# A change to a kernel

A Trainium2 kernel in raw Bass. Each change is traced through the code before it is run; then its result is given, and at the end why.

## The inputs

From the reference program:

~~~python
D_MODEL = 1024
BATCH = 1
SEQ = 256
DEPTH = 2
GRID_W = 64
CTX_LEN = 256
HEAD_DIM = 128
A_HEADS = 4
A_KV_HEADS = 2
B_HEADS = 4
B_KV_HEADS = 2
Q_WIDTH = (A_HEADS + B_HEADS) * HEAD_DIM
KV_WIDTH = 2 * (A_KV_HEADS + B_KV_HEADS) * HEAD_DIM
BLOCK = 128
WINDOW = 128
ROPE_THETA = 10000.0
FNET_GROUPS = 4
D_FF = 2816
CONV_W = 3
N_MOD = 6
N_ATTN_LAYERS = (DEPTH + 1) // 2
N_FOURIER_LAYERS = DEPTH // 2
EPS = 1e-6
F32 = jnp.float32
N_META = 16
DEEPNORM_ALPHA = (2 * DEPTH) ** 0.25
DEEPNORM_BETA = (8 * DEPTH) ** -0.25
LN_EPS = 1e-5
RG_WIDTH = 1344
RG_BLOCKS = 8
RG_BLOCK_W = RG_WIDTH // RG_BLOCKS
RG_CONV_W = 4
RG_C = 8.0
GLA_HEADS = 4
GLA_DK = D_MODEL // 2 // GLA_HEADS
GLA_DV = D_MODEL // GLA_HEADS
GLA_QK = GLA_HEADS * GLA_DK
GLA_VD = GLA_HEADS * GLA_DV
GLA_RANK = 16
GLA_TAU = 16.0
GLA_CHUNK = 64
GLA_PAD = (-N_META) % GLA_CHUNK
D_FF_2 = 3584
N_EXPERTS = 8
TOP_K = 2
N_REC = (DEPTH + 1) // 2
N_GLA = DEPTH // 2
_drawn_inputs = setup_inputs
def setup_inputs(seed=0):
    out = dict(first_inputs(seed))
    for name, value in second_inputs(seed + 1).items():
        if name != "x":
            out[name + "_2"] = value
    return out
def setup_inputs(seed=0):
    import zlib
    import numpy as np
    out = dict(_drawn_inputs(seed))
    spreads = {}
    factors = {'q_norm_g': 8.0,
     'k_norm_g': 8.0,
     'sink': 22.936,
     'ffn_conv_b': 3.286,
     'rg_b_gates_2': 7.722,
     'gla_b_gate_2': 35.6,
     'gla_norm_g_2': 8.0,
     'gla_w_gate_up_2': 8.0}
    for name, (base, spread) in spreads.items():
        noise = np.random.default_rng([zlib.crc32(name.encode()), seed]).standard_normal(out[name].shape)
        drawn = base * np.exp(spread * noise) if base else spread * noise
        out[name] = __import__('jax').numpy.asarray(drawn.astype(out[name].dtype))
    for name, factor in factors.items():
        out[name] = (out[name] * factor).astype(out[name].dtype)
    return out
~~~

## The kernel

This version passes the check below. Parts that the changes do not touch are left out, as marked.

~~~python
from contextlib import ExitStack
import numpy as np
import concourse.bass as bass
from concourse import mybir
F32 = mybir.dt.float32
I32 = mybir.dt.int32
F32R = mybir.dt.float32r
ACT = mybir.ActivationFunctionType
ALU = mybir.AluOpType
AX = mybir.AxisListType
P = 128
D = 1024
KT = D // P
SEQ, CTX, META = 256, 256, 16
# ... lines 15 to 30 left out
CHUNK = 4096
# ... lines 32 to 49 left out
    at = 0
# ... lines 51 to 61 left out
def _share(family, stages, **signals):
    for kind, times in signals.items():
        for n, stage in enumerate(stages):
# ... lines 65 to 72 left out
def block_program(nc, A, OUT, last=None):
    ctx = ExitStack()
    with ctx:
# ... lines 76 to 78 left out
        def sem(name):
            name = SHARED.get(name, (name, 0))[0]
            if name not in sems:
                sems[name] = ctx.enter_context(nc.semaphore(name))
            return sems[name]
        def at(name, value):
            return sem(name), value + SHARED.get(name, (name, 0))[1]
# ... lines 86 to 92 left out
        Y = sb("Y", [P, 2560])
        BIG = sb("BIG", [P, 8704])
        SCR = sb("SCR", [P, 3072])
# ... lines 96 to 99 left out
        MOD = sb("MOD", [P, 2, 48, 2])
        COEF = sb("COEF", [P, 2, 5, KT])
        SM = sb("SM", [P, 64])
        bank = [ctx.enter_context(nc.psum_tensor(f"bank{i}", [P, 512], F32)) for i in range(8)]
# ... lines 104 to 106 left out
        def view(buf, at, *dims):
            n = int(np.prod(dims))
            v = buf[:, at:at + n]
            if len(dims) == 2:
                return v.rearrange("p (a b) -> p a b", b=dims[1])
            if len(dims) == 3:
                return v.rearrange("p (a b c) -> p a b c", b=dims[1], c=dims[2])
            return v
# ... lines 115 to 120 left out
        def weights(name, n, rows, words, used, value):
            for c in range(n):
                slot, turn = len(plan) % RING, len(plan) // RING + 1
                where[name, c] = (slot, 16 * turn)
                plan.append((A[name][c, 0:rows, 0:words(c)], slot, rows, words(c), used, value(c)))
        def one(name, c, rows=P, words=lambda c: CHUNK, used=None, value=None):
            slot, turn = len(plan) % RING, len(plan) // RING + 1
            where[name, c] = (slot, 16 * turn)
            plan.append((A[name][c, 0:rows, 0:words(c)], slot, rows, words(c), used, value(c)))
        def down_words(c):
            return min(CHUNK, FF1T * KT * P - c * CHUNK)
        def rg_words(c):
            return min(6, 2 * RGN - 6 * c) * KT * RGT
        mod_jobs = [(0, c, v) for c in (1, 3) for v in range(2)] + [(0, c, 0) for c in range(4, 12)] + \
                   [(1, c, 0) for c in range(12)]
        mod_number = {job: n for n, job in enumerate(mod_jobs)}
        def mod_used(l):
            return lambda c: mod_number[l, c, 1 if l == 0 and c < 4 else 0] + 1
        for c in range(4):
            if c % 2 == 0:
                one("mod0", c, used="mod_direct", value=lambda c: c // 2 + 1)
            else:
                one("mod0", c, used="mod_sum", value=mod_used(0))
        weights("attn_in", 4, P, lambda c: CHUNK, "qkv_tile", lambda c: [4, 8, 12, 16][c])
        for c in range(4, 12):
            one("mod0", c, used="mod_sum", value=mod_used(0))
        weights("attn_out", 2, P, lambda c: CHUNK, "mix0_tile", lambda c: 4 * c + 4)
        split_first = {"ffn0": 0, "ffn1": FF1T, "ffn2": 2 * FF1T}
# ... lines 149 to 154 stand in the diff
                one("mod1", 6, used="mod_sum", value=mod_used(1))
# ... lines 156 to 162 stand in the diff
        plan_ffn(1)
        for name, c in [("rg_in", 0), ("rg_in", 1), ("rg_in", 2), ("rg_gates", 0), ("rg_gates", 1),
                        ("rg_in", 3), ("rg_in", 4), ("rg_in", 5)]:
            if name == "rg_in":
                one(name, c, words=rg_words, used="rg_proj", value=lambda c: min(2 * RGN, 6 * c + 6))
            else:
                one(name, c, rows=RGT, words=lambda c: 48 * RGT if c < 1 else 16 * RGT,
                    used="rg_gate", value=lambda c: 24 if c < 1 else 32)
        weights("rg_out", 4, RGT, lambda c: CHUNK, "mix2_tile", lambda c: 2 * c + 2)
        weights("ffn_in", FF2T // PAIRS, P, lambda c: CHUNK, "split_lo",
                lambda c: split_first["ffn2"] + PAIRS * (c + 1))
        weights("ffn_out", FF2T * KT // BLK, P, lambda c: CHUNK, "ffn2_down",
                lambda c: min(KT, (BLK * (c + 1) - 1) // FF2T + 1))
        for c, (used, value) in enumerate([("gla_proj", 4), ("gla_proj", 8), ("gla_v", 3), ("gla_v", 6),
                                           ("gla_r", 4), ("gla_r", 8)]):
            one("gla_in", c, used=used, value=lambda c, v=value: v)
        weights("gla_out", 2, P, lambda c: CHUNK, "mix3_tile", lambda c: 4 * c + 4)
        MOE0 = len(plan)
        stages = ["norm0", "attn", "ffn0", "norm1", "four", "ffn1", "rg", "ffn2", "gla", "moe"]
        stages = stages[:stages.index(last) + 1] if last else stages
        def on(s):
            return s in stages
        def take(pe, name, c):
            slot, value = where[name, c]
            pe.wait_ge(*at(f"weights_in{slot}", value))
# ... lines 188 to 222 left out
        def squares_act(act, p, src, T, after):
            name, value, each = after
            for j in range(KT):
                act.wait_ge(*at(name, value + each * j))
                nc.scalar.activation(view(SCR, 0, KT, T)[:, j, :], src[:, j, :], ACT.Square)\
# ... lines 228 to 233 left out
        def rms_act(act, p, src, T, after, shift, dst, out=None):
# ... lines 235 to 237 left out
        def root_act(act, p, T):
            act.wait_ge(*at(p + "_var", 1))
            st = STATC if p == "n0c" else STAT
            nc.scalar.activation(st[:, 1, 0:T], st[:, 0, 0:T], ACT.Sqrt).then_inc(sem(p + "_std"), 1)
        def out_act(act, norm, n, src, read):
            nc.scalar.activation(view(SCR, 0, KT, SEQ)[:, n, :], src, ACT.Square).then_inc(sem(norm + "_sq"), 1)
            nc.scalar.activation(view(Y, 0, KT, SEQ)[:, n, :], src, ACT.Copy).then_inc(sem(read), 1)
# ... lines 245 to 253 left out
        def rms_dve(dve, link, p, src, T, stat, scale, dst, add=None):
# ... lines 255 to 263 left out
        def scale_dve(dve, p, src, T, scale, dst, add=None):
# ... lines 265 to 277 left out
        def res_dve(dve, link, p, stat, l, g):
            yv = view(Y, 0, KT, SEQ)
# ... lines 280 to 283 left out
        def proj_pe(pe, name, p, rhs, T, banks, ready, norm=None):
            for n in range(KT):
# ... lines 286 to 296 left out
                if norm is not None and n >= 1:
                    square_pe(pe, norm, n - 1, T, bank[7])
            if norm is not None:
                square_pe(pe, norm, KT - 1, T, bank[7])
        def proj_act(act, p, banks, norm, early=None):
            for n in range(KT):
                act.wait_ge(*at(p + "_tile", n + 1))
                out_act(act, norm, n, bank[banks[n % len(banks)]][:, 0:SEQ], p + "_read")
                if n == KT // 2 and early is not None:
                    early()
            root_act(act, norm, SEQ)
# ... lines 308 to 328 left out
        def ln_act(act, p, cols, which):
            T = TOK - cols
            for h in range(4):
                act.wait_ge(*at(p + "_centred", h + 1))
                nc.scalar.activation(view(SCR, 0, KT, T)[:, 2 * h:2 * h + 2, :],
                                     X[:, 2 * h:2 * h + 2, cols:TOK], ACT.Square).then_inc(sem(p + "_sq"), 1)
            act.wait_ge(*at(p + "_var", 1))
            nc.scalar.activation(STAT[:, 1, 0:T], STAT[:, 0, 0:T], ACT.Sqrt).then_inc(sem(p + "_std"), 1)
# ... lines 337 to 342 left out
        def ln_dve(dve, link, p, cols, b=(0, 1)):
            T = TOK - cols
            dve.wait_ge(*at(p + "_mean", 1))
            mean = bank[b[0]][:, 0:T].unsqueeze(1).to_broadcast([P, 2, T])
# ... lines 347 to 356 left out
            rstd = STAT[:, 2, 0:T].unsqueeze(1).to_broadcast([P, 2, T])
# ... lines 358 to 363 left out
        def mod_sum(dve, l, c, v):
            n = mod_number[l, c, v]
            w = take(dve, f"mod{l}", c)
            acc = mod_acc(n)
            if n >= 2:
                dve.wait_ge(*at("mod_cols", n - 1))
            for k in range(KT):
                wk, ck, a = w[:, k * 512:(k + 1) * 512], par("cvec", 2 * k + v, 1), acc[k % 2]
                if k < 2:
                    nc.vector.tensor_scalar(a, wk, ck, None, ALU.mult).then_inc(sem("mod_part"), 1)
                else:
                    dve.wait_ge(*at("mod_part", KT * n + k - 1))
                    nc.vector.scalar_tensor_tensor(a, wk, ck, a, ALU.mult, ALU.add).then_inc(sem("mod_part"), 1)
            dve.wait_ge(*at("mod_part", KT * n + KT))
            nc.vector.tensor_tensor(acc[0], acc[0], acc[1], ALU.add).then_inc(sem("mod_sum"), 1)
        def mod_pe(pe, l, c, v):
            n = mod_number[l, c, v]
            pe.wait_ge(*at("mod_sum", n + 1))
            if n >= 1:
                pe.wait_ge(*at("mod_stored", n))
            for t in range(4):
                mm = nc.tensor.matmul(bank[6][:, t * P:(t + 1) * P], mod_acc(n)[0][:, t * P:(t + 1) * P],
                                      ONES[:, :], start=True, stop=True)
            mm.then_inc(sem("mod_cols"), 1)
        def mod_store(dve, l, c, v):
            n = mod_number[l, c, v]
            dve.wait_ge(*at("mod_cols", n + 1))
            nc.vector.tensor_tensor(MOD[:, l, 4 * c:4 * c + 4, v], view(bank[6], 0, 4, P)[:, :, 0],
                                    par("mod_b", 48 * l + 4 * c, 4), ALU.add).then_inc(sem("mod_stored"), 1)
        def direct_pe(pe, c):
            w = take(pe, "mod0", c)
# ... lines 395 to 406 stand in the diff
            dve.wait_ge(*at("mod_stored", n))
        def coef_dve(l, which, m, col, g, plus):
            return nc.vector.scalar_tensor_tensor(COEF[:, l, which, :], MOD[:, l, 8 * m:8 * m + 8, col],
                                                  plus, par("norm_g", (4 * l + g) * KT, KT),
                                                  ALU.add, ALU.mult)
        def shift(l, m, col=0):
            return lambda j: MOD[:, l, 8 * m + j, col:col + 1]
        STATC = view(Y, 0, 3, CTX)
        CTXB = view(BIG, 4096, KT, CTX)
        HCAT = view(HB, 0, KT, CTX + SEQ)
        H = view(HB, 0, KT, SEQ)
        QT = view(BIG, 0, HEADS, SEQ)
        KTT = view(BIG, 2048, 4, CTX + SEQ)
        VT = view(BIG, 4096, 4, 512)
        SQ = view(BIG, 6144, 4, 512)
        PROB = view(SCR, 0, 3, 512)
        ROPE = view(SCR, 1536, 2, SEQ)
        PROT = view(SCR, 2048, P)
        MASK = view(SCR, 2560, 2, SEQ)
        PT = view(Y, 0, 4, SEQ)
        OT = view(HB, 0, HEADS, SEQ)
        normed = [KTT[:, 0, :], KTT[:, 1, :], view(BIG, 0, 512), view(BIG, 512, 512)]
# ... lines 429 to 436 stand in the diff
            for n in range(4):
                for k in range(KT):
                    if n == 0:
                        pe.wait_ge(*at("n0c_out", k + 1))
                    mm = nc.tensor.matmul(bank[n][:, :], w[:, (n * KT + k) * P:(n * KT + k + 1) * P],
                                          HCAT[:, k, :], start=(k == 0), stop=(k == KT - 1))
                mm.then_inc(sem("qkv_tile"), 1)
            for n in range(HEADS):
                if n % 4 == 0:
                    w = take(pe, "attn_in", 1 + n // 4)
                if n >= 3:
                    pe.wait_ge(*at("qkv_read", n - 2))
                for k in range(KT):
                    b = (n % 4) * KT + k
                    mm = nc.tensor.matmul(q_bank[n][:, 0:SEQ], w[:, b * P:(b + 1) * P], HCAT[:, k, CTX:],
# ... lines 452 to 477 stand in the diff
                    pe.wait_ge(*at("probs", u - 2))
                s = bank[u % 3]
                kv = h // 2
                nc_last = nc.tensor.matmul(s[:, :], QT[:, h, q * P:(q + 1) * P], KTT[:, kv, :],
                                           start=True, stop=(h < 4))
                if h >= 4:
                    nc_last = nc.tensor.matmul(s[:, CTX:], IDENT[:, :], MASK[:, q, :], start=False, stop=True)
                nc_last.then_inc(sem("scores"), 1)
            def turn(u):
                pe.wait_ge(*at("probs_normed", u + 1))
                if u >= 2:
                    pe.wait_ge(*at("turned_read", u - 1))
                for t in range(4):
                    mm = nc.tensor.transpose(bank[3 + u % 2][:, t * P:(t + 1) * P],
                                             PROB[:, u % 3, t * P:(t + 1) * P], IDENT[:, :])
                mm.then_inc(sem("turned"), 1)
            def values(h):
                pe.wait_ge(*at("turned_read", 2 * h + 2))
                if h >= 1:
                    pe.wait_ge(*at("heads_read", h))
                col = (h // 2) * P
                for t in range(4):
                    mm = nc.tensor.matmul(bank[5][:, 0:SEQ], VT[:, t, col:col + P],
                                          view(Y, (h % 2) * 1024, 4, SEQ)[:, t, :],
                                          start=(t == 0), stop=(t == 3))
                mm.then_inc(sem("heads"), 1)
            pe.wait_ge(*at("qk_roped", 6))
            for u in range(2 * HEADS + 3):
                if u < 2 * HEADS:
                    scores(u)
                if u % 2 == 1 and u >= 3:
                    mod_pe(pe, 0, 4 + (u - 3) // 2, 0)
                if 2 <= u < 2 * HEADS + 2:
                    turn(u - 2)
                if u >= 4 and u % 2 == 0:
                    values(u // 2 - 2)
            proj_pe(pe, "attn_out", "mix0", OT, SEQ, [0, 1, 2, 3], lambda: pe.wait_ge(*at("heads_read", HEADS)),
                    "n0y")
        def attn_act(act, link):
            for n in range(4):
                act.wait_ge(*at("qkv_tile", n + 1))
                nc.scalar.activation(KTT[:, n, :], bank[n][:, :], ACT.Copy).then_inc(sem("qkv_read"), 1)
# ... lines 520 to 534 stand in the diff
                if u >= 3:
                    act.wait_ge(*at("turned", u - 2))
                nc.scalar.activation(PROB[:, u % 3, :], bank[u % 3][:, :], ACT.Exp, bias=SM[:, 16 + u:17 + u],
                                     scale=SCALE, accum_out=SM[:, 32 + u:33 + u]).then_inc(sem("probs"), 1)
                if h >= 4:
                    nc.scalar.activation(SM[:, 48 + u - 8:49 + u - 8], par("sink", h - 4, 1), ACT.Exp,
                                         bias=SM[:, 16 + u:17 + u]).then_inc(sem("sinks"), 1)
            def turned(u):
                h, q = u // 2, u % 2
                act.wait_ge(*at("turned", u + 1))
                if h >= 2 and q == 0:
                    act.wait_ge(*at("heads", h - 1))
                nc.scalar.activation(view(Y, (h % 2) * 1024, 4, SEQ)[:, :, q * P:(q + 1) * P],
                                     view(bank[3 + u % 2], 0, 4, P), ACT.Copy).then_inc(sem("turned_read"), 1)
            def head(h):
                act.wait_ge(*at("heads", h + 1))
                nc.scalar.activation(OT[:, h, :], bank[5][:, 0:SEQ], ACT.Copy).then_inc(sem("heads_read"), 1)
            for u in range(2 * HEADS + 3):
                if u < 2 * HEADS:
                    exps(u)
                if 2 <= u < 2 * HEADS + 2:
                    turned(u - 2)
                if u >= 4 and u % 2 == 0:
# ... lines 558 to 584 stand in the diff
                dve.wait_ge(*at("scores", u + 1))
                link(nc.vector.reduce_max(SM[:, u:u + 1], bank[u % 3][:, :], AX.X))
                if h >= 4:
                    nc.vector.tensor_scalar(SM[:, 16 + u:17 + u], SM[:, u:u + 1], -SCALE, SM[:, 52 + h:53 + h],
                                            ALU.mult, ALU.min).then_inc(sem("maxima"), 1)
                else:
                    nc.vector.tensor_scalar(SM[:, 16 + u:17 + u], SM[:, u:u + 1], -SCALE, None, ALU.mult)\
                        .then_inc(sem("maxima"), 1)
            def norms(u):
                h = u // 2
                dve.wait_ge(*at("probs", u + 1))
                total = SM[:, 32 + u:33 + u]
                if h >= 4:
                    dve.wait_ge(*at("sinks", u - 7))
                    link(nc.vector.tensor_tensor(total, total, SM[:, 48 + u - 8:49 + u - 8], ALU.add))
                link(nc.vector.reciprocal(total, total))
                nc.vector.tensor_scalar(PROB[:, u % 3, :], PROB[:, u % 3, :], total, None, ALU.mult)\
                    .then_inc(sem("probs_normed"), 1)
            for u in range(2 * HEADS + 1):
                if u < 2 * HEADS:
                    maxima(u)
                if u >= 1:
                    norms(u - 1)
                if u % 2 == 1:
                    mod_sum(dve, 0, 4 + u // 2, 0)
                    if u >= 3:
                        mod_store(dve, 0, 3 + u // 2, 0)
            mod_store(dve, 0, 11, 0)
            mod_stored(dve, 12)
            coef_dve(0, 2, 2, 0, 1, 0.0)
            coef_dve(0, 3, 4, 0, 2, 1.0)
            link(coef_dve(0, 4, 5, 0, 3, 0.0))
        def conv_bank(j):
            return bank[j % 4]
        UT = view(SCR, 0, 2, 2, SEQ)
        SG = view(SCR, 1024, 2, SEQ)
        ACTB = view(BIG, 0, FF1T, SEQ)
        def ffn_pe(pe, l):
            p = f"ffn{l}"
            for j in range(FF1T):
                if j >= 4:
                    pe.wait_ge(*at(p + "_conv", j - 3))
                pair_pe(pe, p, j, [conv_bank(j)[:, part * SEQ:(part + 1) * SEQ] for part in range(2)],
# ... lines 628 to 633 stand in the diff
                for k in range(FF1T):
                    b = n * FF1T + k
                    if b % BLK == 0:
                        w = take(pe, f"down{l}", b // BLK)
                    if n == 0:
                        pe.wait_ge(*at(p + "_act", k + 1))
                    b %= BLK
                    mm = nc.tensor.matmul(bank[4 + n % 2][:, 0:SEQ], w[:, b * P:(b + 1) * P], ACTB[:, k, :],
                                          start=(k == 0), stop=(k == FF1T - 1))
# ... lines 643 to 650 stand in the diff
            high(act, f"up{l}", p, 2, FF1T)
            for j in range(FF1T + 1):
                if j < FF1T:
                    act.wait_ge(*at(p + "_up", j + 1))
                    if j >= 2:
                        act.wait_ge(*at(p + "_act", j - 1))
                    for part in range(2):
                        f = part * FF1T + j
                        a = nc.scalar.activation(UT[:, j % 2, part, :], conv_bank(j)[:, part * SEQ:(part + 1) * SEQ],
                                                 ACT.Identity, bias=par(f"conv_b{l}", f, 1),
                                                 scale=par(f"conv_w{l}", 2 * FF1T + f, 1))
                    a.then_inc(sem(p + "_tap1"), 1)
                if j >= 1:
                    act.wait_ge(*at(p + "_conv", j))
                    nc.scalar.activation(SG[:, (j - 1) % 2, :], UT[:, (j - 1) % 2, 0, :], ACT.Silu)\
                        .then_inc(sem(p + "_silu"), 1)
                high(act, f"up{l}", p, j + SPLIT, FF1T)
            for n in range(KT):
                act.wait_ge(*at(p + "_down", n + 1))
                out_act(act, f"n{l}g", n, bank[4 + n % 2][:, 0:SEQ], p + "_read")
            root_act(act, f"n{l}g", SEQ)
        def ffn_dve(dve, l):
# ... lines 673 to 679 left out
                    nc.vector.scalar_tensor_tensor(t[:, 1:SEQ], u[:, 0:SEQ - 1], par(f"conv_w{l}", f, 1),
                                                   t[:, 1:SEQ], ALU.mult, ALU.add).then_inc(sem(p + "_tap0"), 1)
                for part in range(2):
                    f = part * FF1T + j
                    u = conv_bank(j)[:, part * SEQ:(part + 1) * SEQ]
                    t = UT[:, j % 2, part, :]
                    dve.wait_ge(*at(p + "_tap0", 2 * j + part + 1))
                    a = nc.vector.scalar_tensor_tensor(t[:, 0:SEQ - 1], u[:, 1:SEQ],
                                                       par(f"conv_w{l}", 4 * FF1T + f, 1),
                                                       t[:, 0:SEQ - 1], ALU.mult, ALU.add)
                a.then_inc(sem(p + "_conv"), 1)
            low(dve, f"up{l}", p, 2, FF1T)
            for j in range(FF1T):
                conv(j)
                low(dve, f"up{l}", p, j + SPLIT, FF1T)
                dve.wait_ge(*at(p + "_silu", j + 1))
                dve.wait_ge(*at(p + "_conv", j + 1))
                nc.vector.tensor_tensor(ACTB[:, j, :], SG[:, j % 2, :], UT[:, j % 2, 1, :], ALU.mult)\
                    .then_inc(sem(p + "_act"), 1)
                if l == 0 and j % 4 == 0:
                    c = j // 4
# ... lines 701 to 712 stand in the diff
        def four_pe(pe):
            pe.wait_ge(*at("dft_in", 32))
            for i in range(8):
                t, g = i // 4, i % 4
                pe.wait_ge(*at("n1x_out", 2 * g + 2 if t == 0 else KT))
                if i >= 4:
                    pe.wait_ge(*at("four_read", i - 3))
                for k in range(2):
                    mm = nc.tensor.matmul(bank[i % 4][:, :], H[:, 2 * g + k, t * P:(t + 1) * P], DFTD[:, k, :],
                                          start=(k == 0), stop=(k == 1))
                mm.then_inc(sem("four_ab"), 1)
            for f in range(KT):
                if f == 0:
                    pe.wait_ge(*at("four_read", 8))
                if f >= 2:
                    pe.wait_ge(*at("four_mixed", f - 1))
                g, half = f // 2, f % 2
                for i in range(4):
                    t, part = i // 2, i % 2
                    mm = nc.tensor.matmul(bank[4 + f % 2][:, 0:SEQ],
# ... lines 733 to 751 left out
        RW = view(Y, 0, RGN // 2, T2)
# ... lines 753 to 804 left out
        def rg_act(act):
# ... lines 806 to 813 left out
            for half in range(2):
# ... lines 815 to 838 left out
                nc.scalar.activation(RW[0:RGT, :, :], RW[0:RGT, :, :], ACT.Sqrt, scale=-1.0)\
# ... lines 840 to 950 left out
        GD, GE = (view(Y, GH * TOK * i, GH, TOK) for i in range(2))
        GO = view(Y, 0, KT, SEQ)
# ... lines 953 to 963 left out
        def at_chunk(v, i):
            return chunks(v)[:, :, i:i + 1].to_broadcast([P, GH * NCH, GCH])
# ... lines 966 to 1064 left out
        def gla_act(act):
# ... lines 1066 to 1116 left out
            for s in range(2):
                act.wait_ge(*at("gla_centred", 2 * s + 2))
                nc.scalar.activation(GSQ[:, 4 * s:4 * s + 4, :], GO[:, 4 * s:4 * s + 4, :], ACT.Square)\
                    .then_inc(sem("gla_sq"), 1)
            act.wait_ge(*at("gla_var", 2))
            nc.scalar.activation(flat(GST), flat(GST), ACT.Sqrt).then_inc(sem("gla_std"), 1)
# ... lines 1123 to 1129 left out
        def gla_dve(dve, link):
# ... lines 1131 to 1140 left out
            for i, (dst, src) in enumerate([(GQ1, GQ), (GK1, GK), (GQ, GQ), (GK, GK)]):
# ... lines 1142 to 1159 left out
            for h in range(GH):
                mean = bank[4 + h // 2][:, (h % 2) * SEQ:(h % 2 + 1) * SEQ].unsqueeze(1).to_broadcast([P, 2, SEQ])
# ... lines 1162 to 1181 left out
        YACC = view(Y, 0, KT, SEQ)
# ... lines 1183 to 1233 left out
        def moe_pe(pe):
# ... lines 1235 to 1274 left out
            with pe.Fori(0, n) as i:
# ... lines 1276 to 1286 left out
                for q, (kind, c) in enumerate(MOE_ORDER):
# ... lines 1288 to 1316 left out
        def moe_act(act):
# ... lines 1318 to 1328 left out
            def high(i, h):
                name, value, slot = arrival(i, h // 2)
                if h % 2 == 0:
                    act.wait_ge(*at(name, value))
# ... lines 1333 to 1341 left out
            with act.Fori(0, n) as i:
# ... lines 1343 to 1346 left out
                for q, (kind, c) in enumerate(MOE_ORDER):
# ... lines 1348 to 1366 left out
        def moe_pool(pool):
# ... lines 1368 to 1379 left out
            for q in range(4):
                nc.gpsimd.memset(view(Y, 512 * q, 512), 0.0).then_inc(sem("moe_added"), 1)
        def moe_dve(dve, link):
# ... lines 1383 to 1386 left out
            for t in range(2):
                le = LG[:, t, :].unsqueeze(2).to_broadcast([P, 8, 8])
                lj = LG[:, t, :].unsqueeze(1).to_broadcast([P, 8, 8])
# ... lines 1390 to 1420 left out
            for j in range(OVER):
                m = M3[:, j, :].unsqueeze(1).to_broadcast([P, 2, 8])
# ... lines 1423 to 1430 left out
            ioe = IOE.unsqueeze(1).to_broadcast([P, 3, 8])
# ... lines 1432 to 1463 left out
            with dve.Fori(0, n) as i:
# ... lines 1465 to 1471 left out
                for q, (kind, c) in enumerate(MOE_ORDER):
# ... lines 1473 to 1489 left out
                for q in range(4):
                    acc = view(Y, 512 * q, 512)
# ... lines 1492 to 1498 left out
            sp.dma_start(OUT, xs).then_inc(sem("out_stored"), 16)
            sp.wait_ge(*at("out_stored", 16))
        block = ctx.enter_context(nc.Block())
        @block.sync
        def _(sp):
            need = {"norm0": 4, "attn": 18, "ffn0": 18 + 23 + 6, "norm1": 47, "four": 49, "ffn1": 49 + 17,
                    "rg": 66 + 12, "ffn2": 78 + 21, "gla": 99 + 8}
            count = need.get(last, len(plan))
            assert MOE0 == need["gla"]
            previous = {}
            for src, slot, rows, words, used, value in plan[:count]:
                if slot in previous:
                    sp.wait_ge(*at(previous[slot][0], previous[slot][1]))
                previous[slot] = (used, value)
                sp.dma_start(ring[0:rows, slot, 0:words], src).then_inc(sem(f"weights_in{slot}"), 16)
            if on("moe"):
                moe_sync(sp, previous)
            out_sync(sp)
        @block.tensor
        def _(pe):
# ... lines 1519 to 1529 stand in the diff
            if on("ffn0"):
                rms_pe(pe, "n0f", SEQ, bank[7])
                ffn_pe(pe, 0)
            if on("norm1"):
                rms_pe(pe, "n1x", SEQ, bank[7])
            if on("four"):
                four_pe(pe)
            if on("ffn1"):
                rms_pe(pe, "n1f", SEQ, bank[7])
                ffn_pe(pe, 1)
            if on("rg"):
                rg_pe(pe)
                ln_pe(pe, "ln0", M0, "mix2_read")
            if on("ffn2"):
                swiglu_pe(pe)
                ln_pe(pe, "ln1", M0, "ffn2_read")
            if on("gla"):
                gla_pe(pe)
                ln_pe(pe, "ln2", X0, "mix3_read")
            if on("moe"):
# ... lines 1550 to 1552 left out
        def _(act):
# ... lines 1554 to 1558 left out
            act.dma_start(PROT, A["prot"]).then_inc(tin, 16)
# ... lines 1560 to 1567 left out
            act.dma_start(ROPE, A["rope"]).then_inc(sem("rope_in"), 16)
# ... lines 1569 to 1592 left out
                ln_act(act, "ln1", M0, 1)
            if on("gla"):
                gla_act(act)
                ln_act(act, "ln2", X0, 2)
            if on("moe"):
                moe_act(act)
                ln_act(act, "ln3", X0, 3)
        @block.gpsimd
        def _(pool):
            nc.gpsimd.memset(ONES[:, :], 1.0).then_inc(sem("consts"), 1)
            nc.gpsimd.memset(X[:, :, 0:PADT], 0.0).then_inc(sem("consts"), 1)
            if on("gla"):
                gla_pool(pool)
            if on("moe"):
                moe_pool(pool)
        @block.vector
        def _(dve):
            chain = [0]
            def link(ins):
                chain[0] += 1
                ins.then_inc(sem("dve_chain"), 1)
# ... lines 1614 to 1628 stand in the diff
            link(coef_dve(0, 1, 1, 1, 0, 1.0))
            scale_dve(dve, "n0x", xs, SEQ, lambda j: COEF[:, 0, 0, j:j + 1], HCAT[:, :, CTX:])
            scale_dve(dve, "n0c", CTXB, CTX, lambda j: COEF[:, 0, 1, j:j + 1], HCAT[:, :, 0:CTX])
            if on("attn"):
                attn_dve(dve, link)
                split_start(dve, low, 0)
                res_dve(dve, link, "n0y", bank[7], 0, 2)
            if on("ffn0"):
                rms_dve(dve, link, "n0f", xs, SEQ, bank[7], lambda j: COEF[:, 0, 3, j:j + 1], H)
                lo_dve(dve, 0)
                ffn_dve(dve, 0)
# ... lines 1640 to 1647 stand in the diff
                split_start(dve, low, 1)
                res_dve(dve, link, "n1y", bank[7], 1, 2)
            if on("ffn1"):
# ... lines 1651 to 1656 stand in the diff
                ln_dve(dve, link, "ln0", M0)
            if on("ffn2"):
                swiglu_dve(dve)
                ln_dve(dve, link, "ln1", M0)
            if on("gla"):
                gla_dve(dve, link)
                ln_dve(dve, link, "ln2", X0)
            if on("moe"):
                moe_dve(dve, link)
                ln_dve(dve, link, "ln3", X0, (6, 7))
            final = {"norm0": ("n0c_out", KT), "attn": ("n0y_res", KT), "ffn0": ("n0g_res", KT),
                     "norm1": ("n1x_out", KT), "four": ("n1y_res", KT), "ffn1": ("n1g_res", KT),
                     "rg": ("ln0_out", KT), "ffn2": ("ln1_out", KT), "gla": ("ln2_out", KT),
                     "moe": ("ln3_out", KT)}[stages[-1]]
            dve.wait_ge(*at(final[0], final[1]))
            nc.vector.memset(SM[:, 0:1], 0.0).then_inc(sem("out_ready"), 1)
def _feature_major(a):
    return np.ascontiguousarray(a.T.reshape(-1, P, a.shape[0]).transpose(1, 0, 2))
def _columns(v, tile=P):
    c = v.reshape(-1, tile).T
    return np.concatenate([c, np.zeros((P - tile, c.shape[1]), v.dtype)]) if tile < P else c
# ... lines 1678 to 1696 left out
def _constants():
# ... lines 1698 to 1703 left out
    rope = np.stack([np.cos(ang), np.sin(ang)], axis=1).astype(f)
# ... lines 1705 to 1714 left out
    c, s = np.cos(a), np.sin(a)
    dftd = np.concatenate([c, s], axis=1).reshape(2, P, 512).transpose(1, 0, 2)
    dftl = np.stack([c, -s]).reshape(2, 2, P, 256).transpose(2, 0, 1, 3) / 256
    return {"rope": rope, "prot": prot, "ident": np.eye(P, dtype=f), "mask": np.ascontiguousarray(mask),
            "dftd": np.ascontiguousarray(dftd, dtype=f), "dftl": np.ascontiguousarray(dftl, dtype=f)}
def layout(i):
# ... lines 1721 to 1752 left out
    ups = [q for q, (kind, _) in enumerate(MOE_ORDER) if kind == "up"]
    downs = [q for q, (kind, _) in enumerate(MOE_ORDER) if kind == "down"]
# ... lines 1755 to 1759 left out
        at, n = PCOLS[name]
# ... lines 1761 to 1795 left out
~~~

## The check

Each version is built for the chip and then run in the instruction-level simulator with its race detector on. The run must end, and the outputs must be finite and agree with the reference within bounds. A version can fail by a data race, a semaphore race, a deadlock, NaN or inf, wrong values, a read of memory that it has not written, or a refusal by the build. The simulator fills memory that was never written with NaN and refuses most reads of bytes that still belong to an earlier tile.

## Change 1, to the kernel above

~~~diff
--- before.py
+++ after.py
@@ -149,6 +149,8 @@
         def plan_ffn(l):
             for c in range(FF1T // PAIRS):
                 one(f"up{l}", c, used="split_lo", value=lambda c: split_first[f"ffn{l}"] + PAIRS * (c + 1))
+                if l == 1 and c in (2, 4):
+                    one("mod1", 9 + c // 2, used="mod_sum", value=mod_used(1))
                 if l == 0 and c % 2 == 0:
                     one("mod1", c // 2, used="mod_sum", value=mod_used(1))
             if l == 0:
@@ -156,7 +158,7 @@
             for c in range(6):
                 one(f"down{l}", c, words=down_words, used=f"ffn{l}_down",
                     value=lambda c: min(KT, (BLK * (c + 1) - 1) // FF1T + 1))
-                if l == 0 and c < 5:
+                if l == 0 and c < 3:
                     one("mod1", 7 + c, used="mod_sum", value=mod_used(1))
         plan_ffn(0)
         weights("four_out", 2, P, lambda c: CHUNK, "mix1_tile", lambda c: 4 * c + 4)
@@ -395,12 +397,12 @@
             for t in range(4):
                 o = 2 * (2 * c + t)
                 for k in range(KT):
-                    mm = nc.tensor.matmul(bank[7][:, o:o + 2], w[:, k * 512 + t * P:k * 512 + (t + 1) * P],
+                    mm = nc.tensor.matmul(bank[7 if c == 0 else 3][:, o:o + 2], w[:, k * 512 + t * P:k * 512 + (t + 1) * P],
                                           par("cvec", 2 * k, 2), start=(k == 0), stop=(k == KT - 1))
             mm.then_inc(sem("mod_direct"), 1)
         def direct_store(dve, c):
             dve.wait_ge(*at("mod_direct", c // 2 + 1))
-            nc.vector.tensor_tensor(MOD[:, 0, 4 * c:4 * c + 4, :], view(bank[7], 4 * c, 4, 2),
+            nc.vector.tensor_tensor(MOD[:, 0, 4 * c:4 * c + 4, :], view(bank[7 if c == 0 else 3], 4 * c, 4, 2),
                                     par("mod_b", 4 * c, 4).unsqueeze(2).to_broadcast([P, 4, 2]), ALU.add)\
                 .then_inc(sem("direct_stored"), 1)
         def mod_stored(dve, n):
@@ -429,8 +431,10 @@
         roped = [KTT[:, 0:2, CTX:], KTT[:, 2:4, CTX:]] + [QT[:, 2 * i:2 * i + 2, :] for i in range(4)]
         q_bank = [bank[i] for i in (4, 5, 7, 0, 1, 2, 3, 4)]
         v_bank = [bank[i] for i in (5, 7, 0, 1)]
-        s_bank = [bank[i] for i in (4, 2, 3, 5)]
-        rot_bank = [bank[i] for i in (7, 0)]
+        s_bank = [bank[i] for i in (2, 3, 4, 6)]
+        rot_bank = [bank[i] for i in (2, 3)]
+        ROPE_ORDER = [1, 4, 5, 0, 2, 3]
+        ROPE_NORMED = {0: 2, 2: 3, 3: 4}
         def attn_pe(pe):
             pe.wait_ge(*at("n0x_out", KT))
             w = take(pe, "attn_in", 0)
@@ -452,26 +456,40 @@
                                           start=(k == 0), stop=(k == KT - 1))
                 mm.then_inc(sem("qkv_tile"), 1)
             w = take(pe, "attn_in", 3)
-            for t in range(4):
+            def value_tile(t):
                 pe.wait_ge(*at("qkv_read", 6 + t))
                 for k in range(KT):
                     mm = nc.tensor.matmul(v_bank[t][:, :], HCAT[:, k, t * P:(t + 1) * P],
                                           w[:, k * 512:(k + 1) * 512], start=(k == 0), stop=(k == KT - 1))
                 mm.then_inc(sem("qkv_tile"), 1)
-            for i in range(4):
+            def square_sum(i):
                 pe.wait_ge(*at("qk_sq", i + 1))
-                if i == 0:
-                    pe.wait_ge(*at("qkv_read", 13))
+                pe.wait_ge(*at("qkv_read", [10, 11, 12, 12][i]))
                 nc.tensor.matmul(s_bank[i][:, :], ONES[:, :], SQ[:, i, :], start=True, stop=True)\
                     .then_inc(sem("qk_sum"), 1)
-            for i in range(6):
-                pe.wait_ge(*at("qk_normed", [2, 2, 3, 4, 4, 4][i]))
-                if i < 2:
-                    pe.wait_ge(*at("qkv_read", 16))
-                else:
-                    pe.wait_ge(*at("qk_roped", i - 1))
-                nc.tensor.matmul(rot_bank[i % 2][:, :].rearrange("p (a b) -> p a b", a=2), PROT, roped[i],
+            def rotate(n):
+                i = ROPE_ORDER[n]
+                pe.wait_ge(*at("qk_var", 2))
+                if i in ROPE_NORMED:
+                    pe.wait_ge(*at("qk_normed", ROPE_NORMED[i]))
+                if n >= 2:
+                    pe.wait_ge(*at("qk_roped", n - 1))
+                nc.tensor.matmul(rot_bank[n % 2][:, :].rearrange("p (a b) -> p a b", a=2), PROT, roped[i],
                                  start=True, stop=True).then_inc(sem("qk_rot"), 1)
+            value_tile(0)
+            square_sum(0)
+            square_sum(1)
+            value_tile(1)
+            square_sum(2)
+            square_sum(3)
+            rotate(0)
+            value_tile(2)
+            rotate(1)
+            rotate(2)
+            value_tile(3)
+            for n in range(3, 6):
+                rotate(n)
+            pe.wait_ge(*at("qkv_read", 16))
             def scores(u):
                 h, q = u // 2, u % 2
                 if u >= 3:
@@ -520,15 +538,17 @@
             for n in range(HEADS):
                 act.wait_ge(*at("qkv_tile", 5 + n))
                 nc.scalar.activation(QT[:, n, :], q_bank[n][:, 0:SEQ], ACT.Copy).then_inc(sem("qkv_read"), 1)
+                if n in (1, 2, 3, 4):
+                    i = n - 1
+                    act.wait_ge(*at("qkv_read", [1, 2, 6, 8][i]))
+                    nc.scalar.activation(SQ[:, i, :], normed[i], ACT.Square).then_inc(sem("qk_sq"), 1)
             for t in range(4):
                 act.wait_ge(*at("qkv_tile", 13 + t))
                 nc.scalar.activation(VT[:, t, :], v_bank[t][:, :], ACT.Copy).then_inc(sem("qkv_read"), 1)
-                act.wait_ge(*at("qkv_read", [1, 2, 6, 8][t]))
-                nc.scalar.activation(SQ[:, t, :], normed[t], ACT.Square).then_inc(sem("qk_sq"), 1)
-            for i in range(4):
-                act.wait_ge(*at("qk_var", i + 1))
-                nc.scalar.activation(view(Y, 512 * i, 512), view(Y, 512 * i, 512), ACT.Sqrt)\
-                    .then_inc(sem("qk_std"), 1)
+                for i in [(), (0, 1), (2, 3), ()][t]:
+                    act.wait_ge(*at("qk_var", i + 1))
+                    nc.scalar.activation(view(Y, 512 * i, 512), view(Y, 512 * i, 512), ACT.Sqrt)\
+                        .then_inc(sem("qk_std"), 1)
             def exps(u):
                 h = u // 2
                 act.wait_ge(*at("maxima", u + 1))
@@ -558,27 +578,40 @@
                     head(u // 2 - 2)
             proj_act(act, "mix0", [0, 1, 2, 3], "n0y", lambda: split_start(act, high, 0))
         def attn_dve(dve, link):
-            for i in range(4):
+            def mean_square(i):
                 dve.wait_ge(*at("qk_sum", i + 1))
                 nc.vector.tensor_scalar(view(Y, 512 * i, 512), s_bank[i][:, :], 1.0 / HD, EPS,
                                         ALU.mult, ALU.add).then_inc(sem("qk_var"), 1)
-            for i in range(4):
+            def norm(i):
                 dve.wait_ge(*at("qk_std", i + 1))
                 link(nc.vector.reciprocal(view(Y, 512 * i, 512), view(Y, 512 * i, 512)))
                 nc.vector.scalar_tensor_tensor(normed[i], normed[i], par("kg" if i < 2 else "qg"),
                                                view(Y, 512 * i, 512), ALU.mult, ALU.mult)\
                     .then_inc(sem("qk_normed"), 1)
-            dve.wait_ge(*at("qk_normed", 4))
-            dve.wait_ge(*at("rope_in", 16))
-            cos = ROPE[:, 0, :].unsqueeze(1).to_broadcast([P, 2, SEQ])
-            sin = ROPE[:, 1, :].unsqueeze(1).to_broadcast([P, 2, SEQ])
-            for i in range(6):
-                dve.wait_ge(*at("qk_rot", i + 1))
-                t = SQ[:, i % 2, :].rearrange("p (a b) -> p a b", a=2)
-                nc.vector.tensor_tensor(t, rot_bank[i % 2][:, :].rearrange("p (a b) -> p a b", a=2), sin,
+            def rope(n):
+                i = ROPE_ORDER[n]
+                cos = ROPE[:, 0, :].unsqueeze(1).to_broadcast([P, 2, SEQ])
+                sin = ROPE[:, 1, :].unsqueeze(1).to_broadcast([P, 2, SEQ])
+                if i in ROPE_NORMED:
+                    dve.wait_ge(*at("qk_normed", ROPE_NORMED[i]))
+                dve.wait_ge(*at("qk_rot", n + 1))
+                t = SQ[:, n % 2, :].rearrange("p (a b) -> p a b", a=2)
+                nc.vector.tensor_tensor(t, rot_bank[n % 2][:, :].rearrange("p (a b) -> p a b", a=2), sin,
                                         ALU.mult)
                 link(nc.vector.tensor_tensor(roped[i], roped[i], cos, ALU.mult))
                 nc.vector.tensor_tensor(roped[i], roped[i], t, ALU.add).then_inc(sem("qk_roped"), 1)
+            dve.wait_ge(*at("rope_in", 16))
+            for i in range(4):
+                mean_square(i)
+            norm(0)
+            rope(0)
+            norm(1)
+            norm(2)
+            rope(1)
+            rope(2)
+            norm(3)
+            for n in range(3, 6):
+                rope(n)
             link(nc.vector.tensor_scalar(SM[:, 56:60], par("sink"), -1.0, None, ALU.mult))
             def maxima(u):
                 h = u // 2
@@ -628,6 +661,8 @@
                         HHI, HLO, f"n{l}f_lo")
                 if l == 0 and j % 4 == 2:
                     mod_pe(pe, 1, j // 4, 0)
+                if l == 1 and j in (6, 10):
+                    mod_pe(pe, 1, 9 + j // 4, 0)
             for n in range(KT):
                 if n >= 2:
                     pe.wait_ge(*at(p + "_read", n - 1))
@@ -643,8 +678,8 @@
                 mm.then_inc(sem(p + "_down"), 1)
                 if n >= 1:
                     square_pe(pe, f"n{l}g", n - 1, SEQ, bank[7])
-                if l == 0 and (n < 6 or n == KT - 1):
-                    mod_pe(pe, 1, 5 + n if n < 6 else 11, 0)
+                if l == 0 and n < 5:
+                    mod_pe(pe, 1, 5 + n, 0)
             square_pe(pe, f"n{l}g", KT - 1, SEQ, bank[7])
         def ffn_act(act, l):
             p = f"ffn{l}"
@@ -701,12 +736,17 @@
                     mod_sum(dve, 1, c, 0)
                     if c >= 1:
                         mod_store(dve, 1, c - 1, 0)
+                if l == 1 and j in (4, 8, 12):
+                    if j < 12:
+                        mod_sum(dve, 1, 9 + j // 4, 0)
+                    if j > 4:
+                        mod_store(dve, 1, 8 + j // 4, 0)
             if l == 0:
-                for c in range(6, 12):
+                for c in range(6, 10):
                     mod_sum(dve, 1, c, 0)
                     mod_store(dve, 1, c - 1, 0)
-                mod_store(dve, 1, 11, 0)
-                mod_stored(dve, len(mod_jobs))
+                mod_store(dve, 1, 9, 0)
+            mod_stored(dve, len(mod_jobs) - (2 if l == 0 else 0))
         AB = view(BIG, 0, 2, 4, 512)
         DFTD = view(BIG, 4096, 2, 512)
         DFTL = view(BIG, 5120, 2, 2, SEQ)
@@ -1519,11 +1559,13 @@
             pe.wait_ge(*at("tables_in", 48))
             pe.wait_ge(*at("silu_c", 1))
             pe.wait_ge(*at("consts", 2))
+            direct_pe(pe, 0)
             rms_pe(pe, "n0x", SEQ, bank[4])
             rms_pe(pe, "n0c", SEQ, bank[5])
-            for c in (0, 2):
-                direct_pe(pe, c)
-            for job in mod_jobs[:4]:
+            for job in mod_jobs[:2]:
+                mod_pe(pe, *job)
+            direct_pe(pe, 2)
+            for job in mod_jobs[2:4]:
                 mod_pe(pe, *job)
             if on("attn"):
                 attn_pe(pe)
@@ -1614,15 +1656,18 @@
                 dve.wait_ge(*at("dve_chain", chain[0]))
             dve.wait_ge(*at("params_in", 16))
             dve.wait_ge(*at("silu_c", 1))
+            for job in mod_jobs[:2]:
+                mod_sum(dve, *job)
             root_dve(dve, link, "n0x", SEQ, bank[4])
             root_dve(dve, link, "n0c", CTX, bank[5])
-            for n, job in enumerate(mod_jobs[:4]):
+            for job in mod_jobs[:2]:
+                mod_store(dve, *job)
+            for job in mod_jobs[2:4]:
                 mod_sum(dve, *job)
-                if n >= 1:
-                    mod_store(dve, *mod_jobs[n - 1])
             direct_store(dve, 0)
             direct_store(dve, 2)
-            mod_store(dve, *mod_jobs[3])
+            for job in mod_jobs[2:4]:
+                mod_store(dve, *job)
             mod_stored(dve, 4)
             dve.wait_ge(*at("direct_stored", 2))
             coef_dve(0, 0, 1, 0, 0, 1.0)
@@ -1640,8 +1685,7 @@
                 res_dve(dve, link, "n0g", bank[7], 0, 4)
                 coef_dve(1, 0, 1, 0, 0, 1.0)
                 coef_dve(1, 2, 2, 0, 1, 0.0)
-                coef_dve(1, 3, 4, 0, 2, 1.0)
-                link(coef_dve(1, 4, 5, 0, 3, 0.0))
+                link(coef_dve(1, 3, 4, 0, 2, 1.0))
             if on("norm1"):
                 rms_dve(dve, link, "n1x", xs, SEQ, bank[7], lambda j: COEF[:, 1, 0, j:j + 1], H)
             if on("four"):
@@ -1651,6 +1695,7 @@
                 rms_dve(dve, link, "n1f", xs, SEQ, bank[7], lambda j: COEF[:, 1, 3, j:j + 1], H)
                 lo_dve(dve, 1)
                 ffn_dve(dve, 1)
+                link(coef_dve(1, 4, 5, 0, 3, 0.0))
                 res_dve(dve, link, "n1g", bank[7], 1, 4)
             if on("rg"):
                 rg_dve(dve, link)
~~~

### Trace

**Step 1. Hunks in order.**
- `plan_ffn`: mod1 chunks 10 and 11 move from the down0 loads to after up1 chunks 2 and 4.
- `direct_pe`/`direct_store`: c=2 moves from bank 7 to bank 3.
- Attention tables: `s_bank` becomes (2,3,4,6), `rot_bank` (2,3); `ROPE_ORDER` and `ROPE_NORMED` are new.
- `attn_pe`: value tiles, square sums and rotations interleave, with new waits.
- `attn_act`: squares move into the Q loop, square roots into the V loop.
- `attn_dve`: norms and ropes interleave; the `rope_in` wait moves up.
- `ffn_pe`/`ffn_dve`: mod1 jobs 10 and 11 run in layer 1; `mod_stored` thresholds change.
- Prelude on PE and DVE is reordered; `coef_dve(1, 4, ...)` moves after `ffn_dve(dve, 1)`.

**Step 2. The plan.** With FF1T = 22, `18 + 23 + 6` agrees with 11 up, 6+1+5 mod and 6 down entries, so PAIRS is 2. ffn0 now has 27 entries and ffn1 19 in place of 17. The total before `MOE0` stays 107, so the assert holds. `one("mod1", 9 + c // 2` gives 10 at c=2 and 11 at c=4, with values 23 and 24. The intermediate `need` numbers no longer match exactly, but the full run takes `len(plan)`.

**Step 3. Are mod1 10 and 11 summed, multiplied and stored consistently?** In layer 0 DVE sums 0..5 at j=0,4,..,20 and stores 0..4, then sums 6..9, storing 5..8, then stores 9. PE runs jobs 0..4 at j=2..18 and 5..9 at n=0..4. Ten of each: `mod_stored` reaches 22, matching `len(mod_jobs) - 2`.

Layer 1 on DVE: j=4 sums 10; j=8 sums 11 and stores 10; j=12 stores 11. PE: j=6 does 10 (`mod_sum` 23, `mod_stored` 22), j=10 does 11 (24, 23). DVE's store at j=8 needs `mod_cols` 23, from PE at j=6, which needs `conv` 3 and the j=4 sum. PE at j=10 needs `conv` 7, the j=8 sum and store 10; DVE at j=12 then finds `mod_cols` 24. No cycle.

Ring order: mod1 10 follows up1 chunk 2 and is consumed at j=4, exactly the spacing mod1 1 has behind up0 chunk 2. Mod1 11 likewise matches mod1 2. No later up chunk is needed before it at a greater distance than in layer 0.

**Step 4. Who reads chunks 10 and 11?** They fill MOD columns 40..47, which is m=5. `coef_dve(1, 4, 5, ...)` reads them after `mod_stored` 24. The m=4 coefficient reads 32..39, chunks 8 and 9, covered by 22. The remaining layer-0-end coefficients use m=1 and m=2. The moved coefficient is linked before `res_dve(..."n1g"...)`. Bank 6 has no other printed user in ffn1: convolutions use 0–3, down 4–5, squares 7. The address of `mod_acc` is left out; its ffn1 use mirrors ffn0, but the bytes cannot be checked here.

**Step 5. Prelude.** DVE sums jobs 0 and 1, neither needing `mod_cols`, then does both roots. PE does direct 0, both rms sums, mod 0, mod 1. Mod 1 needs `mod_stored` 1, which DVE gives after the roots, and from PE those need only the rms sums already issued. DVE stores 0 and 1, then sums 2 (`mod_cols` 1) and 3 (`mod_cols` 2). PE's direct 2 needs only its weights. DVE then waits `mod_direct` 2, and PE's mod 2 and 3 wait for `mod_stored` 2 and 3. Every wait has an earlier producer.

Could DVE read a bank PE is writing? `direct_store(0)` reads bank 7 columns 0..7 while PE may write bank 3 or 6. `direct_store(2)` reads bank 3 columns 8..15 after `mod_direct` 2, while PE writes only bank 6, itself guarded. PSUM rules from the Trainium skill make bank × quadrant the unit of collision, and the move to bank 3 separates these. Attention reuses 3 and 7 only after `n0x_out` KT, which depends on the coefficients. The DVE head still waits `params_in` and `silu_c` before its sums.

**Step 6. Attention banks on PE.** ACT's `qkv_read` is 4 after the K/V-side tiles, 5+n after Q head n, and 13+t after V tile t. Q heads 5, 6, 7 occupy banks 2, 3, 4.
- `square_sum` waits 10, 11, 12 for banks 2, 3, 4: exactly those reads. Bank 6 last held mod job 3, stored before `n0x_out`.
- `value_tile` waits 6..9 for banks 5, 7, 0, 1, formerly Q1..Q4: exact.
- Rotations 0 and 1 write banks 2 and 3 after `qk_var` 2, when mean squares 0 and 1 have been read out. Rotation n≥2 waits `qk_roped` n-1, freeing the bank of n-2.
- `scores` starts after `qkv_read` 16 and `qk_roped` 6, so banks 0, 1 and 2 are free. Bank 4's mean square precedes norm(2) through `qk_var`/`qk_std`. Bank 6's precedes norm(3) likewise, hence any later `mod_pe`.

**Step 7. Data under the new squares and ropes.** Squares run after Q heads 1..4 with waits 1, 2, 6, 8: KTT 0, KTT 1, QT 0–1 (reads 5, 6), QT 2–3 (reads 7, 8). All are written by then.

Rope order: n=0 uses KTT 2–3, n=1 QT 4–5, n=2 QT 6–7, none of them in `normed`. Their ACT writes are behind the `qkv_read` 12 PE already waited for. n=3 (KTT 0–1) needs `qk_normed` 2, n=4 (QT 0–1) 3, n=5 (QT 2–3) 4; the dictionary says the same. Q and K stay paired with their own table entries.

SQ[0] and SQ[1] become rope scratch only after DVE passed `qk_sum` 4, so PE has read every square. `Y[0:2048]` reuses STATC bytes after the scale on the same DVE queue; the wait through `qk_sum` follows `n0c_out`, so that read has completed.

**Step 8. Can the three engines stall in attention?** PE: V0, S0, S1, V1, S2, S3, R0, V2, R1, R2, V3, R3–R5. ACT: V0; V1 then roots 0, 1; V2 then roots 2, 3; V3. S2 and S3 need `qk_sq` 3 and 4, made in the Q loop. DVE completes four mean squares, and ACT's roots 0, 1 need only V1. After norm(0), DVE rope(0) needs R0, which needs `qk_var` 2. Norm(2) needs root 2, which needs V2, issued ahead of R1. Rope(2) needs R2, which needs `qk_roped` 1. Norm(3) needs root 3. R3..R5 then need `qk_roped` 2, 3, 4 and `qk_normed` 2, 3, 4, all earlier on DVE. It drains.

The earlier `rope_in` wait depends on ACT's DMA, printed at line 1567 in the block's prelude; the waits around it are left out, and nothing printed ties it to later DVE work.

**Step 9. Semaphores and operands.** Each altered semaphore keeps one incrementing engine and its old total: `qk_sq`, `qk_var`, `qk_std` and `qk_normed` 4, `qk_rot` and `qk_roped` 6, `mod_sum` 24. No operand form is new: the same matmuls to one bank each and the same single-PSUM-input vector ops.

**Step 10. Forecast.** No fault was followed to failure. The riskiest access is the reuse of banks 2 and 3 by rotations after the square sums, closed by `pe.wait_ge(*at("qk_var", 2))` and `qk_roped`. The remaining doubt is the unprinted placement of `mod_acc` in ffn1. The version should pass.

Verdict before the run: it passes the check (chance of passing: 88 in 100).

### Result

The version passed the check.

## Why change 1 passed

A near version failed with a data race:

~~~text
PsumBankConflict: PSUM bank conflict (core 0): DVE READ(bank7) and the earlier PE WRITE(bank7) both use PSUM bank 7, partitions 0-31, and nothing orders them: the earlier instruction is PE instruction #88 and engine DVE is only synchronized with PE instructions through #56.
Prior Instruction I-680 :  PE Matmult out=[dt.float32@bank7_set+14:[[512, 128], [1, 2]]] in=[dt.float32@PAR_set+14:[[1442, 128], [1, 2]], dt.float32@ring_set+12160:[[12288, 128], [1, 128]]] start_tensor_calc=False stop_tensor_calc=True tile_size=(128, 128) tile_position=(0, 0)  update:S[mod_direct]++1
[cut]
~~~

From that version to this one:

~~~diff
--- before.py
+++ after.py
@@ -398,10 +398,10 @@
                 o = 2 * (2 * c + t)
                 for k in range(KT):
-                    mm = nc.tensor.matmul(bank[7][:, o:o + 2], w[:, k * 512 + t * P:k * 512 + (t + 1) * P],
+                    mm = nc.tensor.matmul(bank[7 if c == 0 else 3][:, o:o + 2], w[:, k * 512 + t * P:k * 512 + (t + 1) * P],
                                           par("cvec", 2 * k, 2), start=(k == 0), stop=(k == KT - 1))
             mm.then_inc(sem("mod_direct"), 1)
         def direct_store(dve, c):
             dve.wait_ge(*at("mod_direct", c // 2 + 1))
-            nc.vector.tensor_tensor(MOD[:, 0, 4 * c:4 * c + 4, :], view(bank[7], 4 * c, 4, 2),
+            nc.vector.tensor_tensor(MOD[:, 0, 4 * c:4 * c + 4, :], view(bank[7 if c == 0 else 3], 4 * c, 4, 2),
                                     par("mod_b", 4 * c, 4).unsqueeze(2).to_broadcast([P, 4, 2]), ALU.add)\
                 .then_inc(sem("direct_stored"), 1)
~~~

The weakest place is the reordered prelude. PE now issues `direct_pe(pe, 2)` after the first two `mod_pe` jobs, while DVE's `direct_store(dve, 0)` waits only for `mod_direct` 1. DVE has also passed `mod_cols` 2 through the first two `mod_store` calls, but nothing makes it wait for the second direct group. `bank[7 if c == 0 else 3]` keeps that read in bank 7 while PE writes bank 3. `direct_store(dve, 2)` reads bank 3 only after `mod_direct` 2.

In the near version both groups used bank 7. The earlier access in the message writes `bank7_set+14`, the last matmul of c=2 (2 * (2 * 2 + 3) = 14). DVE was synchronized through PE #56, and 88 - 56 = 32 is exactly the 4 × 8 matmuls of that group. The DVE read is cut from the message, but `direct_store(dve, 0)` is the likely one, since the other store waits for that group's increment. Columns 0..7 and 8..15 differ, yet the rule, in the message and the PSUM page alike, goes by bank and 32-partition quadrant.

The original kernel also shared bank 7, but both direct groups preceded every `mod_pe`, and DVE's `mod_store` calls waited on `mod_cols` before `direct_store(dve, 0)`. The near version on a chip: not run.

The trace in hindsight. Step 5 decided it: it asked whether DVE could read a bank PE was writing, and closed it with "the move to bank 3 separates these". Step 10 ranked the reuse of banks 2 and 3 in attention as riskier, but the near run puts the fault in the prelude.

Step 8 is false in one detail: "printed at line 1567". Lines 1560 to 1567 are left out, so the `rope_in` DMA is line 1568. The other counts recompute, including 27 and 19 plan entries, `mod_stored` 22 and 24, and `qkv_read` 10, 11, 12.

Steps 4 and 8 left open `mod_acc` and the waits around the ROPE load; the pass settles both for the simulator.

To carry over. When a PE group is moved past the semaphore that a DVE read of an earlier group waits on, check whether both groups share a PSUM bank and quadrant; disjoint columns do not separate them, and an earlier wait may have been covering the pair by accident of order.
